# A change to a kernel

A Trainium2 kernel in Tile for eight cores. Each change is traced through the code before it is run; then its result is given, and at the end why.

## The inputs

From the reference program:

~~~python
D_MODEL = 2048
BATCH = 1
SEQ = 256
DEPTH = 2
N_EVEN = (DEPTH + 1) // 2
N_ODD = DEPTH // 2
DN_ALPHA = (2.0 * DEPTH) ** 0.25
DN_BETA = (8.0 * DEPTH) ** -0.25
LN_EPS = 1e-5
CS_BLOCK = 128
POOL_WIDTH = D_MODEL // 2
POOL_WINDOWS = (2, 4, 8, 16)
POOL_GROUPS = len(POOL_WINDOWS)
POOL_GROUP_DIM = POOL_WIDTH // POOL_GROUPS
SB_HEADS = 8
SB_HEAD_DIM = (D_MODEL - POOL_WIDTH) // SB_HEADS
SB_WIDTH = SB_HEADS * SB_HEAD_DIM
SB_BLOCK = 128
EVEN_IN = POOL_WIDTH + 3 * SB_WIDTH
EVEN_MIX = POOL_WIDTH + SB_WIDTH
SGU_WIDTH = D_MODEL
SGU_GROUPS = 8
SGU_GROUP_DIM = SGU_WIDTH // SGU_GROUPS
SGU_CHUNK = 128
ODD_IN = 2 * SGU_WIDTH
FFN_DIM = 5632
N_EXPERTS = 8
TOP_K = 2
EXPERT_DIM = 1408
kernel_name = 'hybrid_pool_stickbreak_sgu_moe_deepnorm'
_first_inputs = setup_float32
_narrow_inputs = setup_float32
~~~

The reference program's inputs, by name, type and shape, before any split over the cores:

~~~text
x: bfloat16 [1, 256, 2048]
even_w_in: bfloat16 [1, 2048, 4096]
even_pool_w: bfloat16 [1, 4, 256, 256]
even_pool_scale: bfloat16 [1, 1024]
even_w_out: bfloat16 [1, 2048, 2048]
even_ln1_g: bfloat16 [1, 2048]
even_ln1_b: bfloat16 [1, 2048]
even_ffn_w_gu: bfloat16 [1, 2048, 11264]
even_ffn_w_down: bfloat16 [1, 5632, 2048]
even_ln2_g: bfloat16 [1, 2048]
even_ln2_b: bfloat16 [1, 2048]
odd_w_in: bfloat16 [1, 2048, 4096]
odd_sgu_ln_g: bfloat16 [1, 2048]
odd_sgu_ln_b: bfloat16 [1, 2048]
odd_sgu_w: bfloat16 [1, 8, 128, 128]
odd_sgu_b: bfloat16 [1, 8, 128]
odd_w_out: bfloat16 [1, 2048, 2048]
odd_ln1_g: bfloat16 [1, 2048]
odd_ln1_b: bfloat16 [1, 2048]
odd_router: bfloat16 [1, 2048, 8]
odd_moe_w_gu: bfloat16 [1, 8, 2048, 2816]
odd_moe_w_down: bfloat16 [1, 8, 1408, 2048]
odd_ln2_g: bfloat16 [1, 2048]
odd_ln2_b: bfloat16 [1, 2048]
~~~

## The kernel

This version passes the check below. Parts that the changes do not touch are left out, as marked.

~~~python
import math
import numpy as np
from concourse import mybir
import concourse.bass as bass
BF = mybir.dt.bfloat16
F32 = mybir.dt.float32
I32 = mybir.dt.int32
ACT = mybir.ActivationFunctionType
ALU = mybir.AluOpType
AX = mybir.AxisListType
G8 = [list(range(8))]
ALPHA = 4.0 ** 0.25
EPS = 1e-5
NEG = -30000.0
A8 = ("core_a", "core_b", "hbm")
def input_shard_spec():
    return {
        "even_pool_w": (None, ("core_a", "core_b"), None, "hbm"),
        "even_pool_scale": (None, A8),
        "odd_sgu_ln_g": (None, A8),
        "odd_sgu_ln_b": (None, A8),
        "odd_sgu_w": (None, A8, None, None),
        "odd_sgu_b": (None, A8, None),
        "odd_moe_w_gu": (None, A8, None, None),
        "odd_moe_w_down": (None, A8, None, None),
    }
# ... lines 27 to 36 left out
    ident = np.eye(128, dtype=np.float32)
# ... lines 38 to 48 left out
    trile = (j <= k).astype(np.float32)
# ... lines 50 to 55 left out
def kernel(tc, ins, outs):
    nc = tc.nc
    V, S, P, T = nc.vector, nc.scalar, nc.gpsimd, nc.tensor
# ... lines 59 to 65 left out
    es = ExitStack()
    cpool = es.enter_context(tc.sbuf_pool(name="const", bufs=1))
    wa = es.enter_context(tc.sbuf_pool(name="wa", bufs=1))
    wb = es.enter_context(tc.sbuf_pool(name="wb", bufs=11))
    ap_ = es.enter_context(tc.sbuf_pool(name="acts", bufs=1))
    pmm = es.enter_context(tc.psum_pool(name="pmm", bufs=2))
    pbig = es.enter_context(tc.psum_pool(name="pbig", bufs=4))
    psm = es.enter_context(tc.psum_pool(name="psm", bufs=2))
    def WA(name, n, off):
        return wa.tile([128, 16, n], BF, name=name, offset=off)
    def WB(name):
        return wb.tile([128, 2048], BF, name=name, tag="wb")
    SYNC, NOSYNC = mybir.DependencyClass.Sync, mybir.DependencyClass.NoSync
    def after(i, j, cls=NOSYNC):
        tc.add_manual_dep(i.ins, j.ins.name, mybir.DependencyInfo(cls, mybir.DependencyReason.DATA), reason="order")
    chain, pend = [], []
    DEPTH = 3
    def wload(us, out, in_, key=None):
        pend.append((us, out, in_, key))
    def emit(ev=None):
        us, out, in_, key = pend.pop(0)
        i = nc.sync.dma_start(out=out() if callable(out) else out, in_=in_)
        if ev is not None:
            after(i, ev, SYNC)
        if len(chain) >= DEPTH:
            after(i, chain[-DEPTH], SYNC)
        if chain:
            after(i, chain[-1])
        chain.append(i)
        return us
    def loads(us, ev=None):
        while us > 0 and pend:
            us -= emit(ev)
            ev = None
    def need(key):
        while any(p[3] == key for p in pend):
            emit()
    x = ins["x"][0]
    cb = cpool.tile([128, 528], BF, name="cb")
    nc.scalar.dma_start(out=cb[:], in_=cb_d[:, :])
    ident, sel, trile, trilt, ones_b = cb[:, 0:128], cb[:, 128:144], cb[:, 144:272], cb[:, 272:400], cb[:, 400:528]
# ... lines 107 to 109 left out
    nc.sync.dma_start(out=xt1[:], in_=x[128:256, :])
    win = ins["even_w_in"][0].rearrange("(c p) f -> p c f", p=128)
    wqk = []
    for i in range(4):
# ... lines 114 to 118 left out
    cf = cpool.tile([128, 1088], F32, name="cf")
# ... lines 120 to 128 left out
    band = cpool.tile([128, 2, 256], BF, name="band")
    nc.sync.dma_start(out=band[:], in_=band_d[bass.ds(pid, 1)].rearrange("a p h t -> (a p) h t"))
    poolw = cpool.tile([128, 2, 128], BF, name="poolw")
    nc.sync.dma_start(out=poolw[:], in_=ins["even_pool_w"][0, 0].rearrange("(j p) d -> p j d", p=128))
    vrow = cpool.tile([128, 128], BF, name="vrow")
    prow = cpool.tile([16, 128], BF, name="prow")
    lnk = ("even_ln1", "even_ln2", "odd_ln1", "odd_ln2")
    for q, k in enumerate(lnk):
        for e, sfx in enumerate("gb"):
            nc.sync.dma_start(out=vrow[(2 * q + e) * 16:(2 * q + e + 1) * 16, :], in_=ins[f"{k}_{sfx}"][0].rearrange("(c p) -> c p", p=128))
    nc.sync.dma_start(out=prow[0:1, :], in_=ins["even_pool_scale"][0:1, :])
    brows = ap_.tile([16, 2048], BF, name="brows", tag="brz")
    wo = [WB("wo0"), WB("wo1")]
    nc.sync.dma_start(out=wo[0][:], in_=ins["even_w_out"][0, bass.ds(pid * 128, 128), :])
    nc.sync.dma_start(out=wo[1][:], in_=ins["even_w_out"][0, bass.ds(pid * 128 + 1024, 128), :])
    xo = WB("xo")
    for h in range(2):
        nc.sync.dma_start(out=xo[h * 16:(h + 1) * 16, :], in_=x[bass.ds(pid * 16 + h * 128, 16), :])
    gusrc = ins["even_ffn_w_gu"][0].rearrange("(c p) f -> p c f", p=128)
    fgu = []
    for g in range(2):
        t = WA(f"fgu{g}", 704, g * 22528)
        for c in range(0, 16, 4):
            for u in range(2):
                wload(1.09, t[:, c:c + 4, u * 352:(u + 1) * 352], gusrc[:, c:c + 4, bass.ds(pid * 704 + u * 5632 + g * 352, 352)])
        fgu.append(t)
    FJ = [(g, o, m) for g in range(2) for o, m in ((0, 128), (128, 128), (256, 96))]
    fd = [None] * 6
    lazy = {}
    def lz(key, mk, idx):
        def f():
            if key not in lazy:
                lazy[key] = mk()
            return idx(lazy[key])
        return f
    for j, (g, o, m) in enumerate(FJ):
        wload(1.59, lz(f"fd{j}", lambda j=j: WB(f"fd{j}"), lambda t, m=m: t[0:m, :]), ins["even_ffn_w_down"][0, bass.ds(pid * 704 + g * 352 + o, m), :], "fd")
    oh = cpool.tile([128, 8], F32, name="oh")
    wload(.1, oh[:], oh_d[bass.ds(pid, 1)].rearrange("a p e -> (a p) e"), "sm")
    rw = cpool.tile([128, 16, 8], BF, name="rw")
    wload(.9, rw[:], ins["odd_router"][0].rearrange("(c p) e -> p c e", p=128), "sm")
    sg = cpool.tile([128, 256], BF, name="sg")
    sb_ = cpool.tile([128, 256], BF, name="sb_")
    wload(.2, sg[:], ins["odd_sgu_ln_g"][0:1, :].broadcast_to([128, 256]), "sm")
    wload(.2, sb_[:], ins["odd_sgu_ln_b"][0:1, :].broadcast_to([128, 256]), "sm")
    sbs = cpool.tile([128, 128], BF, name="sbs")
    wload(.2, sbs[:], ins["odd_sgu_b"][0, 0:1, :].broadcast_to([128, 128]), "sm")
    sw = cpool.tile([128, 128], BF, name="sw")
    wload(.2, sw[:], ins["odd_sgu_w"][0, 0], "sm")
    wload(.2, brows[:], ins["odd_ln1_b"][0:1, :].broadcast_to([16, 2048]), "sm")
    osrc = ins["odd_w_in"][0].rearrange("(c p) f -> p c f", p=128)
    for i in range(4):
        for u in range(2):
            wload(.8, lz(f"wodd{i}", lambda i=i: WB(f"wodd{i}"), lambda t, u=u: t[:].rearrange("p (c f) -> p c f", c=4)[:, :, u * 256:(u + 1) * 256]),
                  osrc[:, 4 * i:4 * i + 4, bass.ds(pid * 256 + u * 2048, 256)], "odd")
    for j in range(2):
        wload(1.59, lz(f"wodo{j}", lambda j=j: WB(f"wodo{j}"), lambda t: t[:]), ins["odd_w_out"][0, bass.ds(pid * 256 + j * 128, 128), :], "odd")
    MG = [(0, 256, 45056, 53248), (256, 256, 61440, 69632), (512, 256, 0, 8192), (1024, 384, 77824, 32768), (768, 256, 16384, 24576)]
    msrc = ins["odd_moe_w_gu"][0, 0].rearrange("(c p) f -> p c f", p=128)
    for f0, n, o0, o1 in MG:
        for c in range(0, 16, 4):
            for u in range(2):
                wload(.8 * n / 256, lz(f"mgu{f0}_{u}", lambda f0=f0, n=n, u=u, o=(o0, o1)[u]: WA(f"mgu{f0}_{u}", n, o), lambda t, c=c: t[:, c:c + 4, :]),
                      msrc[:, c:c + 4, u * 1408 + f0:u * 1408 + f0 + n], f"mgu{f0}")
    MJ = [(f0, f0 // 128 + k, k) for f0, n, _, _ in MG for k in range(n // 128)]
    for j in range(11):
        wload(1.59, lz(f"md{j}", lambda j=j: WB(f"md{j}"), lambda t: t[:]), ins["odd_moe_w_down"][0, 0, j * 128:(j + 1) * 128, :], "md")
    loads(6.5)
    flip = [0]
    def evac(out, in_):
        flip[0] ^= 1
        if flip[0]:
            return V.tensor_copy(out=out, in_=in_)
        return S.activation(out, in_, ACT.Copy)
    epst = cpool.tile([128, 1], F32, name="epst")
    V.memset(epst[:], EPS)
    nhalf = cpool.tile([128, 1], F32, name="nhalf")
    V.memset(nhalf[:], -0.5)
    one_c = cpool.tile([128, 1], F32, name="one_c")
    V.memset(one_c[:], 1.0)
    one1 = cpool.tile([1, 1], F32, name="one1")
    V.memset(one1[:], 1.0)
    LNEXP, SILU, GELU = "natural_log_exp_and_others", "silu_and_others", "gelu_apprx_tanh_and_others"
    def preload(name, prev=None, sync=None):
        i = S.preload_act_table_set(name)
        if prev is not None:
            after(i, prev)
        if sync is not None:
            after(i, sync, SYNC)
        return i
    def exchange(h, dst, src, **kw):
        with tc.collective(replica_groups=G8, shared_outs=[dst], sems=1, stream=f"s{h}") as cc:
            cc.remote_dma_broadcast_einops(dst, src, remote_sem=cc.sems[0], **kw)
            cc.wait_inc(cc.sems[0], 16, acquire=[dst])
    def rs(h, part, recv):
        exchange(h, recv, part, rearrange="R (S a) f -> S (R a) f", sizes={"a": 16})
    def ag(h, dst, src):
        exchange(h, dst, src, repeat="R p f -> S p R f")
    def bc_tok(ap):
        return ap.unsqueeze(1).broadcast_to([128, 16, 16])
    def bc_ch(ap):
        return ap.unsqueeze(2).broadcast_to([128, 16, 16])
    def bc2(ap, n):
        return ap.unsqueeze(1).broadcast_to([128, 16, n])
    def stats(xr, sq, nm, n):
        st = ap_.tile([128, 2 * n], F32, name=f"st{nm}", tag=f"st{nm[1:]}")
        V.tensor_reduce(out=st[:, 0:n], in_=xr.rearrange("p c a -> p a c"), axis=AX.X, op=ALU.add)
        V.tensor_reduce(out=st[:, n:2 * n], in_=sq.rearrange("p c a -> p a c"), axis=AX.X, op=ALU.add)
        return st
    def colstats(st, xr, nm, n, dep=None):
        pst = psm.tile([128, n + 4], F32, name=f"pst{nm}", tag="sm")
# ... lines 240 to 242 left out
        k = ap_.tile([32, 8], F32, name=f"ks{nm}", tag=f"ks{nm[1:]}")
        V.tensor_copy(out=k[0:n, 0:3], in_=pst[0:n, n:n + 3])
        V.scalar_tensor_tensor(out=k[0:n, 3:4], in0=k[0:n, 0:1], scalar=k[0:n, 1:2], in1=epst[0:n, :], op0=ALU.mult, op1=ALU.add)
# ... lines 246 to 252 left out
    class Norm:
        def __init__(self, nm, lk, own_in, own_out):
            self.nm, self.lk, self.own_in, self.own = nm, lk, own_in, own_out
            self.hall = [None, None]
            self.gk, self.bk = vt[:, 32 * lk:32 * lk + 16], vt[:, 32 * lk + 16:32 * lk + 32]
        def front(self, h, recv):
            nm = f"{self.nm}{h}"
            xr = ap_.tile([128, 16, 16], F32, name=f"xr{nm}", tag=f"xr{h}")
            sq = ap_.tile([128, 16, 16], F32, name=f"sq{nm}", tag=f"sq{h}")
            px = psm.tile([128, 16, 16], F32, name=f"px{nm}", tag="sm")
            for c in range(16):
                T.matmul(px[:, c, :], lhsT=recv[:, c * 128:(c + 1) * 128], rhs=sel, start=True, stop=True)
            V.scalar_tensor_tensor(out=xr[:], in0=self.own_in[:, h], scalar=ALPHA, in1=px[:], op0=ALU.mult, op1=ALU.add)
            S.activation(sq[:], xr[:], ACT.Square)
            return xr, stats(xr[:], sq[:], nm, 16)
        def replicate(self, h, rc):
            dg = ap_.tile([16, 16], F32, name=f"dg{self.nm}{h}", tag=f"dg{h}")
            V.tensor_scalar(out=dg[:], in0=id32[0:16, 0:16], scalar1=rc, scalar2=None, op0=ALU.mult)
            pr = psm.tile([128, 16], F32, name=f"pr{self.nm}{h}", tag="sm")
            T.matmul(pr[:], lhsT=ones[0:16, :], rhs=dg[:], start=True, stop=True)
            return pr
        def dmajor(self, h, recv, quota, dep=None):
            nm = self.nm
            xr, st = self.front(h, recv)
            yield
            k, rc, ve = colstats(st, xr[:], f"{nm}{h}", 16, dep)
            V.tensor_tensor(out=xr[:], in0=xr[:], in1=bc_ch(self.gk), op=ALU.mult)
            yield
            pr = self.replicate(h, rc)
            V.tensor_tensor(out=xr[:], in0=xr[:], in1=bc_tok(pr[:]), op=ALU.mult)
            obf = ap_.tile([128, 16, 16], BF, name=f"obf{nm}{h}", tag=f"obf{h}")
            iob = V.tensor_tensor(out=obf[:], in0=xr[:], in1=bc_ch(self.bk), op=ALU.add)
            hall = ap_.tile([128, 8, 16, 16], BF, name=f"hall{nm}{h}", tag=f"hall{h}")
            ag(h, hall[:].rearrange("p r c a -> p r (c a)"), obf[:].rearrange("p c a -> p (c a)"))
            loads(quota, iob)
            V.tensor_tensor(out=self.own[:, h], in0=xr[:], in1=bc_ch(self.bk), op=ALU.add)
            self.hall[h] = hall
            yield
        def routed(self, h, recv, quota, dep=None):
            nm = self.nm
            xr, st = self.front(h, recv)
            yield
            k, rc, ve = colstats(st, xr[:], f"{nm}{h}", 16, dep)
            xb = ap_.tile([128, 16, 16], BF, name=f"xb{nm}{h}", tag=f"obf{h}")
            V.tensor_tensor(out=xb[:], in0=xr[:], in1=bc_ch(self.gk), op=ALU.mult)
            V.tensor_tensor(out=k[0:16, 6:7], in0=ve, in1=rc, op=ALU.mult)
            dgf = ap_.tile([16, 16], F32, name=f"dgf{h}")
            V.tensor_scalar(out=dgf[:], in0=id32[0:16, 0:16], scalar1=k[0:16, 6:7], scalar2=None, op0=ALU.mult)
            dgb = ap_.tile([16, 16], BF, name=f"dgb{h}")
            V.tensor_copy(out=dgb[:], in_=dgf[:])
            yield
            pl = psm.tile([16, 8], F32, name=f"pl{h}", tag="sm")
            for c in range(16):
                T.matmul(pl[:], lhsT=xb[:, c, :], rhs=rw[:, c, :], start=c == 0, stop=False)
            pf = [pbig.tile([16, 4, 128], F32, name=f"pf{nm}{h}{q}", tag="big") for q in range(4)]
            for q in range(4):
                for c in range(4):
                    T.matmul(pf[q][:, c, :], lhsT=xb[:, 4 * q + c, :], rhs=ident, start=c == 0, stop=False)
            T.matmul(pl[:], lhsT=dgf[:], rhs=bw[:], start=False, stop=True)
            tm = ap_.tile([16, 2064], BF, name=f"tm{nm}{h}", tag=f"part{h}")
            lg = ap_.tile([16, 24], F32, name=f"lg{h}")
            V.tensor_scalar(out=lg[:, 0:8], in0=pl[:], scalar1=rc, scalar2=None, op0=ALU.mult)
            V.max(out=lg[:, 8:16], in_=lg[:, 0:8])
            V.tensor_scalar(out=lg[:, 16:17], in0=lg[:, 8:9], scalar1=lg[:, 9:10], scalar2=None, op0=ALU.subtract)
            S.activation(lg[:, 17:18], lg[:, 16:17], ACT.Tanh, scale=0.5)
            for q in range(4):
                T.matmul(pf[q][:].rearrange("p c d -> p (c d)"), lhsT=dgb[:], rhs=brows[:, q * 512:(q + 1) * 512], start=False, stop=True)
                o, i = tm[:, q * 512:(q + 1) * 512], pf[q][:].rearrange("p c d -> p (c d)")
                if q != 1:
                    itm = S.activation(o, i, ACT.Copy, scale=rc)
                else:
                    V.tensor_scalar(out=lg[:, 18:19], in0=lg[:, 17:18], scalar1=-0.5, scalar2=0.5, op0=ALU.mult, op1=ALU.add)
                    e = ap_.tile([16, 16], F32, name=f"eg{h}")
                    V.tensor_scalar(out=e[:, 0:8], in0=lg[:, 0:8], scalar1=lg[:, 9:10], scalar2=lg[:, 18:19], op0=ALU.is_ge, op1=ALU.mult)
                    V.tensor_scalar(out=e[:, 8:16], in0=lg[:, 0:8], scalar1=lg[:, 8:9], scalar2=lg[:, 17:18], op0=ALU.is_equal, op1=ALU.mult)
                    V.tensor_tensor(out=tm[:, 2048:2064].bitcast(F32), in0=e[:, 0:8], in1=e[:, 8:16], op=ALU.add)
                    V.tensor_scalar(out=o, in0=i, scalar1=rc, scalar2=None, op0=ALU.mult)
            all_ = ap_.tile([128, 2064], BF, name=f"htm{nm}{h}", tag=f"hall{h}")
            exchange(h, all_[:].bitcast(F32), tm[:].bitcast(F32), repeat="R a f -> S (R a) f")
            self.hall[h] = all_
            loads(quota, itm)
            V.tensor_tensor(out=xr[:], in0=xr[:], in1=bc_ch(self.gk), op=ALU.mult)
            yield
            pr = self.replicate(h, rc)
            V.tensor_tensor(out=xr[:], in0=xr[:], in1=bc_tok(pr[:]), op=ALU.mult)
            V.tensor_tensor(out=self.own[:, h], in0=xr[:], in1=bc_ch(self.bk), op=ALU.add)
            yield
    preload(LNEXP)
    xT = [ap_.tile([128, 16, 128], BF, name=f"xT{h}", tag=f"hc{h}") for h in range(2)]
    for h, xt in enumerate((xt0, xt1)):
        for b in range(2):
            pt = pbig.tile([128, 8, 128], BF, name=f"pt{h}{b}", tag="big")
            for c in range(8):
                T.transpose(pt[:, c, :], xt[:, (b * 8 + c) * 128:(b * 8 + c + 1) * 128], ident)
            evac(xT[h][:, b * 8:(b + 1) * 8, :], pt[:])
    qk = ap_.tile([128, 2, 256], BF, name="qk", tag="u0")
    pqs = [[(psm if j else pmm).tile([128, 128], F32, name=f"pq{j}{h}", tag="sm" if j else "mm") for h in range(2)] for j in range(2)]
    pvs = [pbig.tile([128, 128], F32, name=f"pv{h}", tag="big") for h in range(2)]
# ... lines 351 to 360 left out
    vv = ap_.tile([128, 2, 128], BF, name="vv", tag="x1")
    for h in range(2):
        evac(vv[:, h, :], pvs[h][:])
    zz = psm.tile([128, 384], F32, name="zz", tag="sm")
    T.matmul(zz[:, 0:256], lhsT=qk[:, 1, 0:128], rhs=qk[:, 0, :], start=True, stop=True)
    T.matmul(zz[:, 256:384], lhsT=qk[:, 1, 128:256], rhs=qk[:, 0, 128:256], start=True, stop=True)
    zs = ap_.tile([128, 384], F32, name="zs", tag="g0")
    V.scalar_tensor_tensor(out=zs[:], in0=zz[:], scalar=1.0 / math.sqrt(128.0), in1=amask, op0=ALU.mult, op1=ALU.add)
    sp = ap_.tile([128, 384], F32, name="sp", tag="g1")
    ex = ap_.tile([128, 384], F32, name="ex", tag="oneg")
# ... lines 371 to 373 left out
    V.scalar_tensor_tensor(out=sp[:], in0=zs[:], scalar=0.0, in1=ex[:], op0=ALU.max, op1=ALU.add)
    ss = psm.tile([128, 384], F32, name="ss", tag="sm")
# ... lines 376 to 379 left out
    V.tensor_tensor(out=zs[:], in0=zs[:], in1=ss[:], op=ALU.subtract)
    aa = ap_.tile([128, 384], BF, name="aa", tag="x0")
    ilast = S.activation(aa[:], zs[:], ACT.Exp)
    pp = ap_.tile([128, 2, 256], BF, name="pp", tag="u1")
    for h in range(2):
        ppp = pbig.tile([128, 256], F32, name=f"ppp{h}", tag="big")
# ... lines 386 to 388 left out
    mixT = ap_.tile([128, 2, 256], BF, name="mixT", tag="m1")
    dT = ap_.tile([128, 2, 256], BF, name="dT", tag="m0")
    pd = psm.tile([128, 2, 256], F32, name="pd", tag="sm")
# ... lines 392 to 395 left out
    V.tensor_copy(out=dT[:], in_=pd[:])
    vt = cpool.tile([128, 129], F32, name="vt")
    pvt = psm.tile([128, 130], BF, name="pvt", tag="sm")
    T.transpose(pvt[:, 0:128], vrow[:], ident)
    T.transpose(pvt[:, 128:129], prow[0:1, :], ident[0:1, 0:1])
    V.tensor_copy(out=vt[:], in_=pvt[:, 0:129])
    py = pmm.tile([128, 256], F32, name="py", tag="mm")
    for j in range(2):
        T.matmul(py[:], lhsT=poolw[:, j, :], rhs=dT[:, j, :], start=j == 0, stop=j == 1)
    V.tensor_scalar(out=mixT[:, 0, :], in0=py[:], scalar1=vt[:, 128:129], scalar2=None, op0=ALU.mult)
    pov = pmm.tile([128, 256], F32, name="pov", tag="mm")
    T.matmul(pov[:, 0:128], lhsT=vv[:, 0, :], rhs=aa[:, 0:128], start=True, stop=True)
    T.matmul(pov[:, 128:256], lhsT=vv[:, 0, :], rhs=aa[:, 128:256], start=True, stop=False)
    T.matmul(pov[:, 128:256], lhsT=vv[:, 1, :], rhs=aa[:, 256:384], start=False, stop=True)
    V.tensor_copy(out=mixT[:, 1, :], in_=pov[:])
    own = ap_.tile([128, 2, 16, 16], F32, name="own")
    po = psm.tile([128, 16, 32], BF, name="po", tag="sm")
    for c in range(16):
        T.transpose(po[:, c, :], xo[0:32, c * 128:(c + 1) * 128], ident[0:32, 0:32])
    for h in range(2):
        V.tensor_copy(out=own[:, h], in_=po[:, :, h * 16:(h + 1) * 16])
    def out_proj(h, lhs_list, rhs_list, nm, quota):
        part = ap_.tile([128, 2064], BF, name=f"part{nm}{h}", tag=f"part{h}")
        n = len(lhs_list)
        pb = [pbig.tile([128, 512], F32, name=f"pb{nm}{h}{q}", tag="big") for q in range(4)]
        for i in range(n):
            for q in range(4):
                T.matmul(pb[q][:], lhsT=lhs_list[i], rhs=rhs_list[i][:, q * 512:(q + 1) * 512], start=i == 0, stop=i == n - 1)
        for q in range(4):
            iev = evac(part[:, q * 512:(q + 1) * 512], pb[q][:])
        recv = ap_.tile([128, 2048], BF, name=f"recv{nm}{h}", tag=f"recv{h}")
        rs(h, part[:, 0:2048], recv[:])
        if quota:
            loads(quota, iev)
        return recv
    ownB = ap_.tile([128, 2, 16, 16], F32, name="ownB")
    na = Norm("a", 0, own, ownB)
    nb = Norm("b", 1, ownB, own)
    nn = Norm("c", 2, own, ownB)
    es.enter_context(tc.manual_schedule(engines={mybir.EngineType.PE}))
    recvs = [out_proj(h, [mixT[:, j, h * 128:(h + 1) * 128] for j in range(2)], wo, "a", (2.1, 3.2)[h]) for h in range(2)]
    pre = preload(SILU, prev=ilast)
    for h in range(2):
        for _ in na.dmajor(h, recvs[h], (2.1, 24)[h]):
            pass
    actT = ap_.tile([128, 11, 256], BF, name="actT", tag="actT")
    def gu(h, j):
        g, o, m = FJ[j]
        pg = pmm.tile([128, 2, 128], F32, name=f"pgf{h}{j}", tag="mm")
        for u in range(2):
            for c in range(16):
                T.matmul(pg[0:m, u, :], lhsT=fgu[g][:, c, u * 352 + o:u * 352 + o + m], rhs=na.hall[h][:, :, c, :], start=c == 0, stop=c == 15)
        sl = ap_.tile([128, 128], F32, name=f"slf{h}{j}", tag=f"u{j % 2}")
        isl = S.activation(sl[0:m, :], pg[0:m, 0, :], ACT.Silu)
        after(isl, pre)
        V.tensor_tensor(out=actT[0:m, j, h * 128:(h + 1) * 128], in0=sl[0:m, :], in1=pg[0:m, 1, :], op=ALU.mult)
        return isl
    def fdown(h):
        need("fd")
        return out_proj(h, [actT[0:FJ[j][2], j, h * 128:(h + 1) * 128] for j in range(6)], [lazy[f"fd{j}"][0:FJ[j][2]] for j in range(6)], "b", (9, 2.4)[h])
    for j in range(6):
        gu(0, j)
    lb0 = nb.dmajor(0, fdown(0), 8)
    need("sm")
    pw = psm.tile([128, 128], BF, name="pw", tag="sm")
    T.transpose(pw[:], sw[:], ident)
    wT = ap_.tile([128, 128], BF, name="wT")
    V.tensor_tensor(out=wT[:], in0=pw[:], in1=trile, op=ALU.mult)
    vtb = cpool.tile([128, 16, 16], BF, name="vtb")
    V.tensor_copy(out=vtb[:], in_=bc_ch(vt[:, 80:96]))
    pbw = psm.tile([16, 8], F32, name="pbw", tag="sm")
    for c in range(16):
        T.matmul(pbw[:], lhsT=vtb[:, c, :], rhs=rw[:, c, :], start=c == 0, stop=c == 15)
    bw = cpool.tile([16, 8], F32, name="bw")
    V.tensor_copy(out=bw[:], in_=pbw[:])
    gu(1, 0)
    gu(1, 1)
    next(lb0)
    gu(1, 2)
    next(lb0)
    gu(1, 3)
    next(lb0)
    gu(1, 4)
    isl = gu(1, 5)
    r1 = fdown(1)
    pre = preload(GELU, prev=isl)
    def wou(c):
        return lazy[f"wodd{c // 4}"][:, (c % 4) * 512:(c % 4) * 512 + 512]
    pus, vgs, balls, uTs = {}, {}, {}, {}
    def sgu_copy(h):
        hc = ap_.tile([128, 16, 128], BF, name=f"hc{h}", tag=f"hc{h}")
        for q in range(4):
            o = hc[:, 4 * q:4 * q + 4].rearrange("p c (r a) -> p c r a", a=16)
            i = nb.hall[h][:, :, 4 * q:4 * q + 4].rearrange("p r c a -> p c r a")
            if q % 2:
                S.activation(o, i, ACT.Copy)
            else:
                V.tensor_copy(out=o, in_=i)
        return hc
    def sgu_u(h, j):
        if j == 0:
            pus[h] = pmm.tile([128, 2, 128], F32, name=f"pu{h}", tag="mm")
        for c in range(16):
            T.matmul(pus[h][:, j, :], lhsT=wou(c)[:, j * 128:(j + 1) * 128], rhs=nb.hall[h][:, :, c, :], start=c == 0, stop=c == 15)
        if j == 1:
            uTs[h] = ap_.tile([128, 2, 128], F32, name=f"uT{h}", tag=f"u{h}")
            i = S.activation(uTs[h][:], pus[h][:], ACT.Gelu_apprx_tanh)
            after(i, pre)
            return i
    def sgu_v(h, hc):
        pvv = pmm.tile([128, 256], F32, name=f"pvv{h}", tag="mm")
        for c in range(16):
            T.matmul(pvv[:], lhsT=hc[:, c, :], rhs=wou(c)[:, 256:512], start=c == 0, stop=c == 15)
        vg = ap_.tile([128, 256], F32, name=f"vg{h}", tag=f"g{h}")
        after(S.activation(vg[:], pvv[:], ACT.Gelu_apprx_tanh), pre)
        bst = ap_.tile([128, 6], F32, name=f"bst{h}")
        ibs = V.bn_stats(out=bst[:], in_=vg[:])
        ball = ap_.tile([128, 8, 6], F32, name=f"ball{h}")
        ag(h, ball[:], bst[:])
        loads(2.4, ibs)
        iv = V.tensor_tensor(out=vg[:], in0=vg[:], in1=sg[:], op=ALU.mult)
        vgs[h], balls[h] = vg, ball
        return iv
    def sgu_mix(h):
        vg, ball, uT = vgs[h], balls[h], uTs[h]
        mv = ap_.tile([128, 2], F32, name=f"mv{h}")
        V.bn_aggr(out=mv[:], in_=ball[:].rearrange("p r f -> p (r f)"))
        rst2 = ap_.tile([128, 1], F32, name=f"rst2{h}")
        V.tensor_scalar(out=rst2[:], in0=mv[:, 1:2], scalar1=EPS, scalar2=None, op0=ALU.add)
        P.tensor_tensor(out=rst2[:], in0=rst2[:], in1=nhalf[:], op=ALU.pow)
        V.tensor_scalar(out=mv[:, 1:2], in0=mv[:, 0:1], scalar1=rst2[:], scalar2=-1.0, op0=ALU.mult, op1=ALU.mult)
        cc_ = ap_.tile([128, 256], F32, name=f"cc{h}", tag=f"m{h}")
        V.scalar_tensor_tensor(out=cc_[:], in0=sg[:], scalar=mv[:, 1:2], in1=sb_[:], op0=ALU.mult, op1=ALU.add)
        vln = ap_.tile([128, 256], BF, name=f"vln{h}", tag=f"vln{h}")
        V.scalar_tensor_tensor(out=vln[:], in0=vg[:], scalar=rst2[:], in1=cc_[:], op0=ALU.mult, op1=ALU.add)
        pm = psm.tile([128, 2, 128], F32, name=f"pm{h}", tag="sm")
        for j in range(2):
            T.matmul(pm[:, j, :], lhsT=vln[:, j * 128:(j + 1) * 128], rhs=wT[:], start=True, stop=True)
        tmp = ap_.tile([128, 2, 128], F32, name=f"mt{h}", tag=f"m{h}")
        V.tensor_tensor(out=tmp[:], in0=pm[:], in1=sbs[:].unsqueeze(1).broadcast_to([128, 2, 128]), op=ALU.add)
        mx = ap_.tile([128, 2, 128], BF, name=f"mx{h}", tag=f"x{h}")
        V.tensor_tensor(out=mx[:], in0=tmp[:], in1=uT[:], op=ALU.mult)
        return out_proj(h, [mx[:, j, :] for j in range(2)], [lazy["wodo0"], lazy["wodo1"]], "c", 2.4)
    need("odd")
    hc = sgu_copy(0)
    sgu_u(0, 0)
    iv = sgu_v(0, hc)
    lb1 = nb.dmajor(1, r1, 3.2, iv)
    next(lb1)
    sgu_u(0, 1)
    next(lb1)
    next(lb1)
    r0 = sgu_mix(0)
    hc = sgu_copy(1)
    sgu_u(1, 0)
    iv = sgu_v(1, hc)
    lc0 = nn.routed(0, r0, 3.2, iv)
    iu = sgu_u(1, 1)
    pre = preload(SILU, prev=iu)
    next(lc0)
    next(lc0)
    next(lc0)
    lc1 = nn.routed(1, sgu_mix(1), 99)
    gates = []
    oneg = ap_.tile([128, 2, 256], BF, name="oneg", tag="oneg")
    ohT = ap_.tile([128, 2, 2, 128], BF, name="ohT", tag="ohT")
    actT = ap_.tile([128, 11, 256], BF, name="actT2", tag="actT")
    sls = [ap_.tile([128, 128], F32, name=f"slm{j}", tag=f"u{j}") for j in range(2)]
    V.memset(actT[:], 0.0)
    pgm = [pmm.tile([128, 2, 128], F32, name=f"pgm{j}", tag="mm") for j in range(2)]
    for j in range(2):
        V.memset(pgm[j][:], 0.0)
        V.memset(sls[j][:], 0.0)
    cnt0 = ap_.tile([128, 1], F32, name="cnt0")
    R = {}
    def route(h):
        htm = nn.hall[h]
        jk = ap_.tile([128, 8], F32, name=f"jk{h}")
        gt = ap_.tile([128, 1], F32, name=f"gt{h}")
        V.tensor_tensor(out=jk[:], in0=htm[:, 2048:2064].bitcast(F32), in1=oh[:], op=ALU.mult)
        V.tensor_reduce(out=gt[:], in_=jk[:], axis=AX.X, op=ALU.add)
        mkb = ap_.tile([128, 1], BF, name=f"mkb{h}")
        mk = ap_.tile([128, 1], F32, name=f"mk{h}")
        V.tensor_scalar(out=mkb[:], in0=gt[:], scalar1=0.0, scalar2=None, op0=ALU.is_gt)
        V.tensor_scalar(out=mk[:], in0=gt[:], scalar1=0.0, scalar2=None, op0=ALU.is_gt)
        pp_ = psm.tile([128, 2], F32, name=f"ppos{h}", tag="sm")
        T.matmul(pp_[:, 0:1], lhsT=trilt, rhs=mkb[:], start=True, stop=True)
        T.matmul(pp_[:, 1:2], lhsT=ones_b, rhs=mkb[:], start=True, stop=True)
        pos = ap_.tile([128, 2], F32, name=f"pos{h}")
        V.tensor_copy(out=pos[:], in_=pp_[:])
        cnt = ap_.tile([1, 4], I32, name=f"cnt{h}")
        V.tensor_scalar(out=cnt[:, 0:1], in0=pos[0:1, 1:2], scalar1=1.0, scalar2=None, op0=ALU.max)
        onel = ap_.tile([128, 128], BF, name=f"onel{h}", tag=f"x{h}")
        V.tensor_scalar(out=onel[:], in0=iota[:, 0:128], scalar1=pos[:, 0:1], scalar2=mk[:], op0=ALU.is_equal, op1=ALU.mult)
        if h == 0:
            V.tensor_copy(out=cnt[:, 1:2], in_=pos[0:1, 1:2])
            V.tensor_copy(out=cnt0[:], in_=pos[:, 1:2])
            R["off"] = V.value_load(cnt[0:1, 1:2], min_val=0, max_val=128)
        else:
            c2 = ap_.tile([1, 1], F32, name="c2")
            V.tensor_tensor(out=c2[:], in0=pos[0:1, 1:2], in1=cnt0[0:1, :], op=ALU.add)
            V.tensor_scalar(out=c2[:], in0=c2[:], scalar1=128.5, scalar2=511.0, op0=ALU.is_ge, op1=ALU.mult)
            V.tensor_scalar(out=cnt[:, 1:2], in0=c2[:], scalar1=1.0, scalar2=None, op0=ALU.add)
        R[h] = (htm, gt, mk, pos, cnt, onel)
        gates.append(gt)
    def gather(h):
        htm, gt, mk, pos, cnt, onel = R[h]
        hg = ap_.tile([128, 16, 128], BF, name=f"hg{h}", tag=f"hc{h}")
        for q in range(4):
            pgt = pbig.tile([128, 4, 128], F32, name=f"pgt{h}{q}", tag="big")
            for k in range(4):
                c = q * 4 + k
                T.matmul(pgt[:, k, :], lhsT=htm[:, c * 128:(c + 1) * 128], rhs=onel[:], start=True, stop=True)
            evac(hg[:, q * 4:q * 4 + 4, :], pgt[:])
        regs = {}
        for nm, eng in (("T", T), ("S", S)):
            n = eng.value_load(cnt[0:1, 0:1], min_val=1, max_val=128)
            r0 = eng.shape_register(h)
            eng.move_shape([r0], [[(1, n)]])
            regs[nm] = r0
        R["hg", h], R["regs", h] = hg, regs
    def onehots(h):
        htm, gt, mk, pos, cnt, onel = R[h]
        if h == 0:
            V.tensor_scalar(out=oneg[:, 0, :], in0=iota, scalar1=pos[:, 0:1], scalar2=mk[:], op0=ALU.is_equal, op1=ALU.mult)
        else:
            V.tensor_tensor(out=pos[:, 0:1], in0=pos[:, 0:1], in1=cnt0[:], op=ALU.add)
            V.tensor_scalar(out=oneg[:, 1, :], in0=iota, scalar1=pos[:, 0:1], scalar2=mk[:], op0=ALU.is_equal, op1=ALU.mult)
            bregs = {}
            for nm, eng in (("T", T), ("S", S), ("V", V)):
                n = eng.value_load(cnt[0:1, 1:2], min_val=1, max_val=512)
                r0 = eng.shape_register(2)
                eng.move_shape([r0], [[(1, n)]])
                bregs[nm] = r0
            R["bregs"] = bregs
        pot = psm.tile([128, 2, 128], BF, name=f"pot{h}", tag="sm")
        for b in range(2):
            T.transpose(pot[:, b, :], oneg[:, h, b * 128:(b + 1) * 128], ident)
        V.tensor_copy(out=ohT[:, :, h, :], in_=pot[:])
    def mgu_block(h, t):
        f0, j, kk = MJ[t]
        need(f"mgu{f0}")
        pg, hg, regs = pgm[t % 2], R["hg", h], R["regs", h]
        for u in range(2):
            for c in range(16):
                T.matmul(pg[:, u, :].shape_from_register(regs["T"]), lhsT=lazy[f"mgu{f0}_{u}"][:, c, kk * 128:(kk + 1) * 128],
                         rhs=hg[:, c, :].shape_from_register(regs["T"]), start=c == 0, stop=c == 15)
        sl = sls[t % 2]
        isl = S.activation(sl[:].shape_from_register(regs["S"]), pg[:, 0, :].shape_from_register(regs["S"]), ACT.Silu)
        after(isl, pre)
        o = actT[:, j, 0:128] if h == 0 else actT[:, j, bass.ds(R["off"], 128)]
        V.tensor_tensor(out=o, in0=sl[:], in1=pg[:, 1, :], op=ALU.mult)
    route(0)
    gather(0)
    next(lc1)
    mgu_block(0, 0)
    mgu_block(0, 1)
    next(lc1)
    mgu_block(0, 2)
    mgu_block(0, 3)
    next(lc1)
    next(lc0)
    mgu_block(0, 4)
    onehots(0)
    mgu_block(0, 5)
    next(lc1)
    for t in range(6, 9):
        mgu_block(0, t)
    route(1)
    mgu_block(0, 9)
    gather(1)
    mgu_block(0, 10)
    mgu_block(1, 0)
    onehots(1)
    bregs = R["bregs"]
    for t in range(1, 11):
        mgu_block(1, t)
    y0 = ap_.tile([128, 2048], BF, name="y0", tag="hall0")
    y1 = ap_.tile([128, 2048], BF, name="y1", tag="hall1")
    V.memset(y1[:], 0.0)
    rB, sB, vB = bregs["T"], bregs["S"], bregs["V"]
    parts = [ap_.tile([128, 2064], BF, name=f"partd{h}", tag=f"part{h}") for h in range(2)]
    recvs = [ap_.tile([128, 2048], BF, name=f"recvd{h}", tag=f"recv{h}") for h in range(2)]
    need("md")
    md = [lazy[f"md{j}"] for j in range(11)]
    def down(q):
        cs = slice(q * 512, (q + 1) * 512)
        pd0 = pbig.tile([128, 512], F32, name=f"pd0{q}", tag="big")
        for i in range(11):
            T.matmul(pd0[:], lhsT=actT[:, i, 0:128], rhs=md[i][:, cs], start=i == 0, stop=i == 10)
        evac(y0[:, cs], pd0[:])
        pd1 = pbig.tile([128, 512], F32, name=f"pd1{q}", tag="big")
        for i in range(11):
            T.matmul(pd1[:].shape_from_register(rB), lhsT=actT[:, i, 128:256], rhs=md[i][:, cs].shape_from_register(rB), start=i == 0, stop=i == 10)
        if q % 2:
            V.tensor_copy(out=y1[:, cs].shape_from_register(vB), in_=pd1[:].shape_from_register(vB))
        else:
            S.activation(y1[:, cs].shape_from_register(sB), pd1[:].shape_from_register(sB), ACT.Copy)
    def scatter(q):
        cs = slice(q * 512, (q + 1) * 512)
        for h in range(2):
            pb = (pmm if h else psm).tile([128, 512], F32, name=f"pbs{h}{q}", tag="mm" if h else "sm")
            T.matmul(pb[:], lhsT=ohT[:, 0, h, :], rhs=y0[:, cs], start=True, stop=False)
            T.matmul(pb[:].shape_from_register(rB), lhsT=ohT[:, 1, h, :], rhs=y1[:, cs].shape_from_register(rB), start=False, stop=True)
            if h:
                V.tensor_scalar(out=parts[h][:, cs], in0=pb[:], scalar1=gates[h][:], scalar2=None, op0=ALU.mult)
            else:
                S.activation(parts[h][:, cs], pb[:], ACT.Copy, scale=gates[h][:])
        if q % 2:
            ds = slice((q - 1) * 512, (q + 1) * 512)
# ... lines 706 to 712 left out
    brz = ap_.tile([32, 2048], BF, name="brz", tag="brz")
    nc.sync.dma_start(out=brz[:], in_=ins["odd_ln2_b"][0:1, :].broadcast_to([32, 2048]))
    gk = vt[:, 96:112]
    xr = ap_.tile([128, 16, 32], F32, name="xrz", tag="hc0")
    sq = ap_.tile([128, 16, 32], F32, name="sqz", tag="hc1")
    for d in range(2):
        sl = slice(d * 8, (d + 1) * 8)
        px = psm.tile([128, 8, 2, 16], F32, name=f"pxz{d}", tag="sm")
# ... lines 721 to 726 left out
    k, rc, ve = colstats(st, xr[:], "zz", 32)
    xb = ap_.tile([128, 16, 32], BF, name="xbz", tag="actT")
    V.tensor_tensor(out=xb[:], in0=xr[:], in1=gk.unsqueeze(2).broadcast_to([128, 16, 32]), op=ALU.mult)
    V.tensor_tensor(out=k[:, 6:7], in0=ve, in1=rc, op=ALU.mult)
    dgb = ap_.tile([32, 32], BF, name="dgbz")
    V.tensor_scalar(out=dgb[:], in0=id32[0:32, :], scalar1=k[:, 6:7], scalar2=None, op0=ALU.mult)
    tm = ap_.tile([32, 2064], BF, name="tmz", tag="part0")
    pf = [pbig.tile([32, 4, 128], F32, name=f"pfz{q}", tag="big") for q in range(4)]
# ... lines 735 to 744 left out
    for h in range(2):
        og = ap_.tile([128, 2048], BF, name=f"og{h}", tag=f"hall{h}")
# ... lines 747 to 750 left out
~~~

## The check

Each version is built for the chip and then run in the instruction-level simulator with its race detector on. The run must end, and the outputs must be finite and agree with the reference within bounds. A version can fail by a data race, a semaphore race, a deadlock, NaN or inf, wrong values, a read of memory that it has not written, or a refusal by the build. The simulator fills memory that was never written with NaN and refuses most reads of bytes that still belong to an earlier tile. Tile gives a tile its slot at its first write; tiles of one tag take their slots in the order in which the code first writes them, while other ready work may be reordered; a deadlock over slots is found when the kernel is built. The race detector takes semaphore waits and drains, with what follows from them, as order. Queue order serves between TensorE's matmuls and transposes, except in the row-tile case below; on another engine it does not order a compute instruction's write after an earlier compute instruction's read, whatever the distance. It also counts as data races, when nothing orders them, two engines on one PSUM bank and 32-partition quadrant, reads included; two matmuls from different row tiles of one tiling mode into one bank and quadrant; and two Pool instructions in which different Q7 cores both read or both write the same 16 partitions, the cores being counted from each operand's start partition. A wait on an engine's compute instruction covers its earlier compute instructions. Most reads of SBUF or PSUM bytes last written under another tensor's name are refused, padding included.

## Change 1, to the kernel above

~~~diff
--- before.py
+++ after.py
@@ -137,7 +137,7 @@
         for e, sfx in enumerate("gb"):
             nc.sync.dma_start(out=vrow[(2 * q + e) * 16:(2 * q + e + 1) * 16, :], in_=ins[f"{k}_{sfx}"][0].rearrange("(c p) -> c p", p=128))
     nc.sync.dma_start(out=prow[0:1, :], in_=ins["even_pool_scale"][0:1, :])
-    brows = ap_.tile([16, 2048], BF, name="brows", tag="brz")
+    brows = ap_.tile([1, 2048], BF, name="brows", tag="brz")
     wo = [WB("wo0"), WB("wo1")]
     nc.sync.dma_start(out=wo[0][:], in_=ins["even_w_out"][0, bass.ds(pid * 128, 128), :])
     nc.sync.dma_start(out=wo[1][:], in_=ins["even_w_out"][0, bass.ds(pid * 128 + 1024, 128), :])
@@ -175,7 +175,7 @@
     wload(.2, sbs[:], ins["odd_sgu_b"][0, 0:1, :].broadcast_to([128, 128]), "sm")
     sw = cpool.tile([128, 128], BF, name="sw")
     wload(.2, sw[:], ins["odd_sgu_w"][0, 0], "sm")
-    wload(.2, brows[:], ins["odd_ln1_b"][0:1, :].broadcast_to([16, 2048]), "sm")
+    wload(.1, brows[:], ins["odd_ln1_b"][0:1, :], "sm")
     osrc = ins["odd_w_in"][0].rearrange("(c p) f -> p c f", p=128)
     for i in range(4):
         for u in range(2):
@@ -298,35 +298,34 @@
             V.tensor_tensor(out=k[0:16, 6:7], in0=ve, in1=rc, op=ALU.mult)
             dgf = ap_.tile([16, 16], F32, name=f"dgf{h}")
             V.tensor_scalar(out=dgf[:], in0=id32[0:16, 0:16], scalar1=k[0:16, 6:7], scalar2=None, op0=ALU.mult)
-            dgb = ap_.tile([16, 16], BF, name=f"dgb{h}")
-            V.tensor_copy(out=dgb[:], in_=dgf[:])
             yield
             pl = psm.tile([16, 8], F32, name=f"pl{h}", tag="sm")
             for c in range(16):
                 T.matmul(pl[:], lhsT=xb[:, c, :], rhs=rw[:, c, :], start=c == 0, stop=False)
-            pf = [pbig.tile([16, 4, 128], F32, name=f"pf{nm}{h}{q}", tag="big") for q in range(4)]
-            for q in range(4):
-                for c in range(4):
-                    T.matmul(pf[q][:, c, :], lhsT=xb[:, 4 * q + c, :], rhs=ident, start=c == 0, stop=False)
             T.matmul(pl[:], lhsT=dgf[:], rhs=bw[:], start=False, stop=True)
             tm = ap_.tile([16, 2064], BF, name=f"tm{nm}{h}", tag=f"part{h}")
             lg = ap_.tile([16, 24], F32, name=f"lg{h}")
             V.tensor_scalar(out=lg[:, 0:8], in0=pl[:], scalar1=rc, scalar2=None, op0=ALU.mult)
             V.max(out=lg[:, 8:16], in_=lg[:, 0:8])
             V.tensor_scalar(out=lg[:, 16:17], in0=lg[:, 8:9], scalar1=lg[:, 9:10], scalar2=None, op0=ALU.subtract)
-            S.activation(lg[:, 17:18], lg[:, 16:17], ACT.Tanh, scale=0.5)
+            self.tanh = S.activation(lg[:, 17:18], lg[:, 16:17], ACT.Tanh, scale=0.5)
+            e = ap_.tile([16, 16], F32, name=f"eg{h}")
             for q in range(4):
-                T.matmul(pf[q][:].rearrange("p c d -> p (c d)"), lhsT=dgb[:], rhs=brows[:, q * 512:(q + 1) * 512], start=False, stop=True)
-                o, i = tm[:, q * 512:(q + 1) * 512], pf[q][:].rearrange("p c d -> p (c d)")
-                if q != 1:
+                pf = pbig.tile([16, 4, 128], F32, name=f"pf{nm}{h}{q}", tag="big")
+                for c in range(4):
+                    T.matmul(pf[:, c, :], lhsT=xb[:, 4 * q + c, :], rhs=ident, start=True, stop=True)
+                o, i = tm[:, q * 512:(q + 1) * 512], pf[:].rearrange("p c d -> p (c d)")
+                if q % 2:
                     itm = S.activation(o, i, ACT.Copy, scale=rc)
+                    if q == 3:
+                        after(itm, self.tanh)
                 else:
+                    V.tensor_scalar(out=o, in0=i, scalar1=rc, scalar2=None, op0=ALU.mult)
+                if q == 2:
                     V.tensor_scalar(out=lg[:, 18:19], in0=lg[:, 17:18], scalar1=-0.5, scalar2=0.5, op0=ALU.mult, op1=ALU.add)
-                    e = ap_.tile([16, 16], F32, name=f"eg{h}")
+                    V.tensor_scalar(out=e[:, 8:16], in0=lg[:, 0:8], scalar1=lg[:, 8:9], scalar2=lg[:, 17:18], op0=ALU.is_equal, op1=ALU.mult)
                     V.tensor_scalar(out=e[:, 0:8], in0=lg[:, 0:8], scalar1=lg[:, 9:10], scalar2=lg[:, 18:19], op0=ALU.is_ge, op1=ALU.mult)
-                    V.tensor_scalar(out=e[:, 8:16], in0=lg[:, 0:8], scalar1=lg[:, 8:9], scalar2=lg[:, 17:18], op0=ALU.is_equal, op1=ALU.mult)
                     V.tensor_tensor(out=tm[:, 2048:2064].bitcast(F32), in0=e[:, 0:8], in1=e[:, 8:16], op=ALU.add)
-                    V.tensor_scalar(out=o, in0=i, scalar1=rc, scalar2=None, op0=ALU.mult)
             all_ = ap_.tile([128, 2064], BF, name=f"htm{nm}{h}", tag=f"hall{h}")
             exchange(h, all_[:].bitcast(F32), tm[:].bitcast(F32), repeat="R a f -> S (R a) f")
             self.hall[h] = all_
@@ -432,7 +431,7 @@
     na = Norm("a", 0, own, ownB)
     nb = Norm("b", 1, ownB, own)
     nn = Norm("c", 2, own, ownB)
-    es.enter_context(tc.manual_schedule(engines={mybir.EngineType.PE}))
+    es.enter_context(tc.manual_schedule(engines={mybir.EngineType.PE, mybir.EngineType.DVE}))
     recvs = [out_proj(h, [mixT[:, j, h * 128:(h + 1) * 128] for j in range(2)], wo, "a", (2.1, 3.2)[h]) for h in range(2)]
     pre = preload(SILU, prev=ilast)
     for h in range(2):
@@ -453,32 +452,6 @@
     def fdown(h):
         need("fd")
         return out_proj(h, [actT[0:FJ[j][2], j, h * 128:(h + 1) * 128] for j in range(6)], [lazy[f"fd{j}"][0:FJ[j][2]] for j in range(6)], "b", (9, 2.4)[h])
-    for j in range(6):
-        gu(0, j)
-    lb0 = nb.dmajor(0, fdown(0), 8)
-    need("sm")
-    pw = psm.tile([128, 128], BF, name="pw", tag="sm")
-    T.transpose(pw[:], sw[:], ident)
-    wT = ap_.tile([128, 128], BF, name="wT")
-    V.tensor_tensor(out=wT[:], in0=pw[:], in1=trile, op=ALU.mult)
-    vtb = cpool.tile([128, 16, 16], BF, name="vtb")
-    V.tensor_copy(out=vtb[:], in_=bc_ch(vt[:, 80:96]))
-    pbw = psm.tile([16, 8], F32, name="pbw", tag="sm")
-    for c in range(16):
-        T.matmul(pbw[:], lhsT=vtb[:, c, :], rhs=rw[:, c, :], start=c == 0, stop=c == 15)
-    bw = cpool.tile([16, 8], F32, name="bw")
-    V.tensor_copy(out=bw[:], in_=pbw[:])
-    gu(1, 0)
-    gu(1, 1)
-    next(lb0)
-    gu(1, 2)
-    next(lb0)
-    gu(1, 3)
-    next(lb0)
-    gu(1, 4)
-    isl = gu(1, 5)
-    r1 = fdown(1)
-    pre = preload(GELU, prev=isl)
     def wou(c):
         return lazy[f"wodd{c // 4}"][:, (c % 4) * 512:(c % 4) * 512 + 512]
     pus, vgs, balls, uTs = {}, {}, {}, {}
@@ -516,13 +489,18 @@
         iv = V.tensor_tensor(out=vg[:], in0=vg[:], in1=sg[:], op=ALU.mult)
         vgs[h], balls[h] = vg, ball
         return iv
-    def sgu_mix(h):
-        vg, ball, uT = vgs[h], balls[h], uTs[h]
+    mvs = {}
+    def sgu_mixa(h):
+        ball = balls[h]
         mv = ap_.tile([128, 2], F32, name=f"mv{h}")
         V.bn_aggr(out=mv[:], in_=ball[:].rearrange("p r f -> p (r f)"))
         rst2 = ap_.tile([128, 1], F32, name=f"rst2{h}")
         V.tensor_scalar(out=rst2[:], in0=mv[:, 1:2], scalar1=EPS, scalar2=None, op0=ALU.add)
         P.tensor_tensor(out=rst2[:], in0=rst2[:], in1=nhalf[:], op=ALU.pow)
+        mvs[h] = mv, rst2
+    def sgu_mixb(h):
+        vg, uT = vgs[h], uTs[h]
+        mv, rst2 = mvs[h]
         V.tensor_scalar(out=mv[:, 1:2], in0=mv[:, 0:1], scalar1=rst2[:], scalar2=-1.0, op0=ALU.mult, op1=ALU.mult)
         cc_ = ap_.tile([128, 256], F32, name=f"cc{h}", tag=f"m{h}")
         V.scalar_tensor_tensor(out=cc_[:], in0=sg[:], scalar=mv[:, 1:2], in1=sb_[:], op0=ALU.mult, op1=ALU.add)
@@ -535,33 +513,66 @@
         V.tensor_tensor(out=tmp[:], in0=pm[:], in1=sbs[:].unsqueeze(1).broadcast_to([128, 2, 128]), op=ALU.add)
         mx = ap_.tile([128, 2, 128], BF, name=f"mx{h}", tag=f"x{h}")
         V.tensor_tensor(out=mx[:], in0=tmp[:], in1=uT[:], op=ALU.mult)
+        return mx
+    def sgu_out(h, mx):
         return out_proj(h, [mx[:, j, :] for j in range(2)], [lazy["wodo0"], lazy["wodo1"]], "c", 2.4)
+    for j in range(6):
+        gu(0, j)
+    lb0 = nb.dmajor(0, fdown(0), 8)
+    need("sm")
+    pw = psm.tile([128, 128], BF, name="pw", tag="sm")
+    T.transpose(pw[:], sw[:], ident)
+    wT = ap_.tile([128, 128], BF, name="wT")
+    V.tensor_tensor(out=wT[:], in0=pw[:], in1=trile, op=ALU.mult)
+    vtb = cpool.tile([128, 16, 16], BF, name="vtb")
+    V.tensor_copy(out=vtb[:], in_=bc_ch(vt[:, 80:96]))
+    pbw = psm.tile([16, 8], F32, name="pbw", tag="sm")
+    for c in range(16):
+        T.matmul(pbw[:], lhsT=vtb[:, c, :], rhs=rw[:, c, :], start=c == 0, stop=c == 15)
+    bw = cpool.tile([16, 8], F32, name="bw")
+    V.tensor_copy(out=bw[:], in_=pbw[:])
+    gu(1, 0)
+    gu(1, 1)
+    next(lb0)
+    gu(1, 2)
+    next(lb0)
+    gu(1, 3)
+    next(lb0)
+    gu(1, 4)
     need("odd")
     hc = sgu_copy(0)
+    isl = gu(1, 5)
+    r1 = fdown(1)
     sgu_u(0, 0)
+    pre = preload(GELU, prev=isl)
     iv = sgu_v(0, hc)
     lb1 = nb.dmajor(1, r1, 3.2, iv)
     next(lb1)
     sgu_u(0, 1)
     next(lb1)
     next(lb1)
-    r0 = sgu_mix(0)
+    sgu_mixa(0)
+    mx = sgu_mixb(0)
     hc = sgu_copy(1)
     sgu_u(1, 0)
+    r0 = sgu_out(0, mx)
     iv = sgu_v(1, hc)
     lc0 = nn.routed(0, r0, 3.2, iv)
-    iu = sgu_u(1, 1)
-    pre = preload(SILU, prev=iu)
     next(lc0)
+    sgu_u(1, 1)
     next(lc0)
+    sgu_mixa(1)
     next(lc0)
-    lc1 = nn.routed(1, sgu_mix(1), 99)
+    pre = preload(SILU, prev=nn.tanh)
+    mx = sgu_mixb(1)
+    r1 = sgu_out(1, mx)
+    lc1 = nn.routed(1, r1, 99)
     gates = []
     oneg = ap_.tile([128, 2, 256], BF, name="oneg", tag="oneg")
     ohT = ap_.tile([128, 2, 2, 128], BF, name="ohT", tag="ohT")
+    actF = actT
     actT = ap_.tile([128, 11, 256], BF, name="actT2", tag="actT")
     sls = [ap_.tile([128, 128], F32, name=f"slm{j}", tag=f"u{j}") for j in range(2)]
-    V.memset(actT[:], 0.0)
     pgm = [pmm.tile([128, 2, 128], F32, name=f"pgm{j}", tag="mm") for j in range(2)]
     for j in range(2):
         V.memset(pgm[j][:], 0.0)
@@ -598,14 +609,20 @@
             V.tensor_scalar(out=cnt[:, 1:2], in0=c2[:], scalar1=1.0, scalar2=None, op0=ALU.add)
         R[h] = (htm, gt, mk, pos, cnt, onel)
         gates.append(gt)
+    def gather_pre(h):
+        R["pg", h] = [pbig.tile([128, 4, 128], F32, name=f"pgt{h}{q}", tag="big") for q in range(4)]
+        for q in range(4):
+            for k in range(4):
+                c = q * 4 + k
+                T.matmul(R["pg", h][q][:, k, :], lhsT=brows[0:1, c * 128:(c + 1) * 128], rhs=ones_b[0:1, :], start=k == 0, stop=False)
     def gather(h):
         htm, gt, mk, pos, cnt, onel = R[h]
         hg = ap_.tile([128, 16, 128], BF, name=f"hg{h}", tag=f"hc{h}")
         for q in range(4):
-            pgt = pbig.tile([128, 4, 128], F32, name=f"pgt{h}{q}", tag="big")
+            pgt = R["pg", h][q]
             for k in range(4):
                 c = q * 4 + k
-                T.matmul(pgt[:, k, :], lhsT=htm[:, c * 128:(c + 1) * 128], rhs=onel[:], start=True, stop=True)
+                T.matmul(pgt[:, k, :], lhsT=htm[:, c * 128:(c + 1) * 128], rhs=onel[:], start=False, stop=k == 3)
             evac(hg[:, q * 4:q * 4 + 4, :], pgt[:])
         regs = {}
         for nm, eng in (("T", T), ("S", S)):
@@ -645,6 +662,7 @@
         after(isl, pre)
         o = actT[:, j, 0:128] if h == 0 else actT[:, j, bass.ds(R["off"], 128)]
         V.tensor_tensor(out=o, in0=sl[:], in1=pg[:, 1, :], op=ALU.mult)
+    gather_pre(0)
     route(0)
     gather(0)
     next(lc1)
@@ -654,25 +672,29 @@
     mgu_block(0, 2)
     mgu_block(0, 3)
     next(lc1)
+    mgu_block(0, 4)
     next(lc0)
-    mgu_block(0, 4)
     onehots(0)
+    V.memset(actT[:, :, 128:256], 0.0)
     mgu_block(0, 5)
     next(lc1)
-    for t in range(6, 9):
-        mgu_block(0, t)
+    gather_pre(1)
+    mgu_block(0, 6)
+    mgu_block(0, 7)
     route(1)
+    mgu_block(0, 8)
+    gather(1)
     mgu_block(0, 9)
-    gather(1)
     mgu_block(0, 10)
     mgu_block(1, 0)
     onehots(1)
     bregs = R["bregs"]
     for t in range(1, 11):
         mgu_block(1, t)
+        if t == 3:
+            y1 = ap_.tile([128, 2048], BF, name="y1", tag="hall1")
+            V.memset(y1[:], 0.0)
     y0 = ap_.tile([128, 2048], BF, name="y0", tag="hall0")
-    y1 = ap_.tile([128, 2048], BF, name="y1", tag="hall1")
-    V.memset(y1[:], 0.0)
     rB, sB, vB = bregs["T"], bregs["S"], bregs["V"]
     parts = [ap_.tile([128, 2064], BF, name=f"partd{h}", tag=f"part{h}") for h in range(2)]
     recvs = [ap_.tile([128, 2048], BF, name=f"recvd{h}", tag=f"recv{h}") for h in range(2)]
~~~

### Trace

1. Hunks in order.
 - `brows` shrinks to [1, 2048] and its load becomes one row.
 - `routed` loses `dgb` and the bias matmul. Each `pf` (tag "big", one bank) is now made inside the q loop, evacuation engines alternate by q, the gate arithmetic moves to q == 2, and the tanh is kept as `self.tanh`.
 - DVE joins PE in `manual_schedule`.
 - `sgu_mix` splits into `sgu_mixa`, `sgu_mixb` and `sgu_out`. The expert-free middle section is reordered, with `need("odd")` and `sgu_copy(0)` ahead of `gu(1, 5)`.
 - The full memset of `actT2` goes; a memset of columns 128:256 comes after `onehots(0)`.
 - `gather_pre` opens the four "big" banks with the bias, and `gather` adds to them.
 - `gather_pre(1)`, `route(1)`, `gather(1)` and the `y1` memset move earlier.

2. Does the bias still reach the experts exactly once? Before, `tm` was `rc*(x*g + ve*rc*b)`. Now `tm` is `rc*(x*g)`, and `gather` forms `htm.T @ onel` on top of `brows[0:1, c*128:(c+1)*128]` times `ones_b[0:1, :]`. `ones_b` serves as an all-ones sum in `route`, so each output column receives b once. A chosen token has one 1 in `onel`, so its column is x·g·rc + b. The columns past the count now hold b where they held 0; only columns below `n` are streamed. With a count of 0, `n` is 1 and column 0 yields a finite activation; in half 1 `ohT` has no 1 in that row, so it is multiplied by 0, and in half 0 the write of `mgu_block(1, t)` at `off` 0 replaces it. The logits keep their own bias through `dgf` and `bw`, and `self.own` adds `self.bk` itself.

3. Accumulation bits, bank pgt{h}{q}: 4·128·4 = 2048 bytes, one whole bank. In `gather_pre`, k = 0 has `start=True`, which clears the bank's bits and writes columns 0:128. k = 1, 2, 3 have start False and find clear bits, so they overwrite and set them. In `gather`, all four k have start False and find set bits, so they add. The Trainium skill's PSUM page states exactly this, with `first_mm` only on the first matmul in a bank and disjoint columns afterwards. `stop` is True only for k = 3, and the same page says `last_mm` has no observable effect. In `routed`, the four matmuls per `pf` each have start True, clearing only bits that nothing later relies on. The data stay.

4. Are the new matmul operands legal? lhsT [1, 128] and rhs [1, 128], both bf16, both at partition 0, output 128×128 fp32. The K = 1 matmuls all sit at row 0, and the K = 128 ones also start at row 0 in the full-height mode, so no two different row tiles of one mode meet in the bank. Row 0 of `brows` is written by the "sm" load, which is emitted well before, by `need("sm")` at the latest. `brz` later takes the slot with its own 32 rows, after `gather_pre(1)` has read.

5. Can the four "big" slots lock? The last makers before `gather_pre(0)`, in order, are pb of `sgu_out(0)`, the pf of lc0 and pb of `sgu_out(1)`, each evacuated within its own step. `gather_pre(0)` then holds 4 slots until `gather(0)`; between them lies only `route(0)`, which uses "sm". The pf of lc1 come at its third `next`, after `gather(0)`. `gather_pre(1)` follows the fourth `next(lc1)`, and up to `gather(1)` only `mgu_block(0, 6..8)` (pmm) and `route(1)` ("sm") run. No "big" tile is wanted while four are held.

6. Does in-order DVE create a cycle with the slots or collectives? `sgu_copy(0)` waits for the gather of `nb.hall[0]`, whose source is written in the third `next(lb0)`, earlier on DVE. The V op of `gu(1, 5)` follows it and is not needed by that exchange. `sgu_mixa(1)` waits for `ball1`, posted in `sgu_v(1)`, earlier. At q == 2, DVE waits for the tanh, whose input `lg[:, 16:17]` is already issued. pmm: `pus[0]` and `pvv0` hold two slots, and `pus[1]` comes after the evacuation of both; the `pgm` memsets come after the last reader of `pus[1]` and `pvv1`. "u0"/"u1": the `sls` memsets follow `sgu_mixb(1)`, the reader of `uT1`. All waits point to earlier code.

7. Weight slots, tag "wb", 11: wo0, wo1, xo, fd0..fd5, wodd0, wodd1 fill them; wodd2, wodd3, wodo0 follow wo0, wo1, xo, and wodo1 follows fd0, which `fdown(1)` still reads. `need("odd")` now stands before `fdown(1)`. Is that a deadlock? The quotas up to `fdown(0)` sum to 6.5+2.1+3.2+2.1+24+9 = 46.9, against about 38.5 for everything through wodo1, so the load was emitted even earlier already. It waits only on the sync queue; `fdown(1)` needs the fd tiles, all loaded, so fd0 is released.

8. Is every byte of `actT2` written before it is read? `mgu_block(0, t)` writes `actT[:, j, 0:128]` in full from `sl[:]` and `pg[:, 1, :]`, whose unstreamed columns were memset. MJ gives j = 0, 1, 2, 3, 4, 5, 8, 9, 10, 6, 7: all eleven. Columns 128:256 are memset before `mgu_block(1, 0)` writes at `off` in 0..128. With off = 0, columns 128:256 stay zero; with off = 128 they are filled. The memset precedes the h = 1 writes in code, and both are DVE writes to one tile, so Tile orders the overlap. `down` reads only written columns. `actF` is a name, with no access.

9. `y1` at t == 3: it takes "hall1" from htm1, last read by `gather(1)`; the gates live in `gt1`. `down` writes and `scatter` reads it later, under the same name. `hg1` takes "hc1" from the sgu copy, whose reader `sgu_v(1)` is past.

10. Tables and manual edges. `nn.tanh` is set by the third `next(lc0)`, before `preload(SILU, prev=nn.tanh)`. `sgu_u(1, 1)` runs its Python before that, so it takes the GELU `pre`. Its Gelu has no explicit edge before the SILU load. Could that give wrong values? The ScalarE page says that a compiler pass puts a load before every activation that needs one, so an odd order costs time. Each `after` names an earlier instruction, so no cycle forms.

11. tm coverage: q = 0, 2 on DVE, q = 1, 3 on ScalarE, and 2048:2064 by the gate add: all 2064 columns are written before the exchange. Each `pf` bank has one reader engine after its matmuls, in a tile of its own. `_tables` and `colstats` are partly left out and are not altered by this change.

12. Weighing: no fault was found. The riskiest access is `gather` adding with start False into banks opened earlier; it is closed by `start=k == 0` in `gather_pre` and by nothing else touching those four slots in between. The next risk is a slot cycle under DVE order, which steps 5 to 7 close. The forecast is a pass.

Verdict before the run: it passes the check (chance of passing: 85 in 100).

### Result

The version deadlocked.

~~~text
concourse.bass_interp.DeadlockException: Deadlock detected!
Tile brz_2904 (needed by I-2905, InstDMACopy from kernel.py::736) is waiting for a slot of tag 'brz' (without tag= or offset=, a tile's tag is its name) of pool 'acts' (bufs=1); all of that tag's slots are held by brows_160.
Tile cnt0_1643 (needed by I-1682, InstTensorCopy from kernel.py::603) is waiting for a slot of tag 'cnt0' (without tag= or offset=, a tile's tag is its name) of pool 'acts' (bufs=1); all of that tag's slots are held by cnt0_1677.
If the tiles on a line above must be live at the same time, raise bufs= for their tag or give some of them another tag.
Core 0, ins I-1684, InstTensorLoad from kernel.py::604 deadlocked waiting for instruction I-1682, InstTensorCopy from kernel.py::603 to start in instruction I-1684
Core 0, ins I-1686, InstRegisterAlu from kernel.py::604 deadlocked waiting for instruction I-1684, InstTensorLoad from kernel.py::604 to start in instruction I-1686
Core 0, ins I-1688, InstRegisterAlu from kernel.py::604 deadlocked waiting for instruction I-1684, InstTensorLoad from kernel.py::604 to start in instruction I-1688
Core 0, ins I-1697, InstTensorCopy from kernel.py::201 deadlocked waiting for instruction I-1691, InstSeqAssert from kernel.py::604 to start in instruction I-1697
Core 0, ins I-1707, InstTensorCopy from kernel.py::201 deadlocked wa
~~~

## Trying a fix

The message's cnt0_1643 is the fp32 tile `cnt0`; cnt0_1677 is `cnt`, whose `name=f"cnt{h}"` is also "cnt0" at h = 0. Untagged, they share one slot. `cnt` is written first. I-1682 at line 603, `V.tensor_copy(out=cnt0[:], ...)`, then needs the slot, but `V.value_load(cnt[0:1, 1:2], ...)` at line 604 (I-1684) still reads `cnt` and stands behind it on DVE. Adding DVE to `manual_schedule` fixed that order; before, the copy could be deferred. The brz_2904 line follows from it: `gather_pre(1)`, the last reader of `brows`, is never reached. The message is cut after its I-1707 line. Both tiles must live together, so `cnt0` needs its own name; moving the copy down would leave it waiting for the loads in `gather(0)`. No other printed untagged names coincide.

~~~diff
--- before.py
+++ after.py
@@ -578,5 +578,5 @@
         V.memset(pgm[j][:], 0.0)
         V.memset(sls[j][:], 0.0)
-    cnt0 = ap_.tile([128, 1], F32, name="cnt0")
+    cnt0 = ap_.tile([128, 1], F32, name="cnt0f")
     R = {}
     def route(h):
~~~

With a slot of its own, the copy into `cnt0` waits only for `pos`, the value load follows it, and `brows` is released after `gather_pre(1)`. The new slot holds one fp32 per partition, while the change removed the two `dgb` tiles, so space should suffice. The remaining risk is a second fault hidden behind the stop, in the DVE order or in the parts left out; none was found in the printed code. Chance of passing: 84 in 100.

The patched version passed the check.

The patched version passed. That bears out the name clash; it was not run on a chip. The patch cures the fault for the check and gives up nothing of the change, only one small slot. "Both tiles must live together" holds only for the order as written: before the change the two shared a slot. Another place to mend is a copy from `pos[:, 1:2]` into `cnt0` written after `gather(0)`, which was not run.

## Why change 1 failed

The deciding rule stands in the message: without `tag=` or `offset=`, a tile's tag is its name. With `bufs=1` for a tag, the second tile of the tag waits for every access of the first. On an engine in `manual_schedule`, such a reader must not stand behind that first write.

The unchanged kernel has the same two names. There DVE was not in the manual schedule, so the copy could be placed after the readers of `cnt`; nothing needs `cnt0` before `route(1)`.

On a chip. The build stops while the instructions are being ordered, so no program exists and nothing reaches a chip.

The trace in hindsight. Step 6 went wrong. It asked whether in-order DVE makes a cycle with the slots, looked at pmm, "u0"/"u1" and the collectives, and closed with "All waits point to earlier code." It never ran `route(0)`. Step 5 passed over the same lines with "between them lies only `route(0)`, which uses "sm"", which is true of PSUM but leaves out the `acts` tiles that `route` makes.

The assumption was that tiles without `tag=` each have a slot to themselves. Expanding `f"cnt{h}"` at h = 0 gives a name already used just above `R = {}`. Listing the DVE order of `route(0)` tile by tile would then have shown a first write that waits on a later instruction of its own queue.

Step 12, "The next risk is a slot cycle under DVE order, which steps 5 to 7 close", is false for the same reason. The load sums of step 7, 46.9 and about 38.5, recount correctly. The patched version changes one name and nothing in the order.

To carry over. When a change fixes an engine's order, expand the name of every tile without `tag=` or `offset=`, f-strings included, and look in each `bufs=1` pool for two that coincide; with more buffers the same holds once a name has more tiles than `bufs`. For each pair, check that no access of the first tile stands after the second tile's first write on that engine, and that none on another engine waits for something that does.
